# A change to a kernel

A Trainium2 kernel in Tile for eight cores. Each change is traced through the code before it is run; then its result is given, and at the end why.

## The inputs

From the reference program:

~~~python
D_MODEL = 1024
BATCH = 1
SEQ = 512
DEPTH = 2
CHUNK = 64
Q_BLOCK = 128
CONV_K = 4
EPS = 1e-6
GLA_HEADS = 4
GLA_DK = 64
GLA_DV = 128
GLA_QK = GLA_HEADS * GLA_DK
GLA_WIDTH = GLA_HEADS * GLA_DV
GLA_GATE_RANK = 16
GLA_GATE_TEMP = 16.0
DIFF_HEADS = 4
DIFF_DH = 64
DIFF_DV = 2 * DIFF_DH
DIFF_QK = DIFF_HEADS * 2 * DIFF_DH
DIFF_WIDTH = DIFF_HEADS * DIFF_DV
MIX_WIDTH = GLA_WIDTH + DIFF_WIDTH
GLA_CONV_WIDTH = 2 * GLA_QK + GLA_WIDTH
SPLIT_SIZES = (GLA_QK, GLA_QK, GLA_WIDTH, GLA_GATE_RANK, GLA_WIDTH,
               DIFF_QK, DIFF_QK, DIFF_WIDTH, DIFF_WIDTH)
IN_WIDTH = 2 * GLA_QK + 2 * GLA_WIDTH + GLA_GATE_RANK + 2 * DIFF_QK + 2 * DIFF_WIDTH
DEPTH_2 = 1
CHUNK_2 = 128
A_WIDTH = D_MODEL
A_HEADS = 8
A_HEAD_DIM = A_WIDTH // A_HEADS
B_WIDTH = D_MODEL
B_GROUPS = 16
B_GROUP_DIM = B_WIDTH // B_GROUPS
CONV_WIDTH = 3
D_FF = ((8 * D_MODEL // 3 + 127) // 128) * 128
N_IN = 2 * A_WIDTH + 3 * B_WIDTH + 2 * D_MODEL
_drawn_inputs = setup_float32
def setup_float32(seed=0):
    out = dict(first_inputs(seed))
    for name, value in second_inputs(seed + 1).items():
        if name != "x":
            out[name + "_2"] = value
    return out
def setup_float32(seed=0):
    import zlib
    import numpy as np
    out = dict(_drawn_inputs(seed))
    spreads = {}
    factors = {'norm_g': 7.128,
     'w_gk': 3.165,
     'b_gk': 8.0,
     'gla_norm_g': 8.0,
     'qn_g': 8.0,
     'kn_g': 8.0,
     'lam_q1': 5.909,
     'lam_k1': 4.574,
     'lam_q2': 4.798,
     'lam_k2': 6.183,
     'diff_norm_g': 8.0,
     'sgu_norm_2': 200.0,
     'sgu_b_2': 200.0,
     'ffn2_norm_2': 83.912,
     'ffn1_norm_2': 8.0,
     'ffn1_w_in_2': 2.867,
     'ffn1_w_out_2': 2.875,
     'mix_norm_2': 5.925}
    for name, (base, spread) in spreads.items():
        noise = np.random.default_rng([zlib.crc32(name.encode()), seed]).standard_normal(out[name].shape)
        drawn = base * np.exp(spread * noise) if base else spread * noise
        out[name] = __import__('jax').numpy.asarray(drawn.astype(out[name].dtype))
    for name, factor in factors.items():
        out[name] = (out[name] * factor).astype(out[name].dtype)
    return out
def setup_inputs():
    return {k: jnp.asarray(v).astype(jnp.bfloat16) for k, v in setup_float32(0).items()}
~~~

## The kernel

This version passes the check below. Parts that the changes do not touch are left out, as marked.

~~~python
import math
import concourse.bass as bass
from concourse import mybir
from concourse.masks import make_identity
AF = mybir.ActivationFunctionType
ALU = mybir.AluOpType
AX = mybir.AxisListType
F32, BF, F16 = mybir.dt.float32, mybir.dt.bfloat16, mybir.dt.float16
G8 = [list(range(8))]
ALL = ("core_a", "core_b", "hbm")
T = 512
SC1 = 1.0 / 16.0
H = 256
# ... lines 14 to 35 left out
class Ev:
    def __init__(self):
        self.t = None
class Sched:
    def __init__(self, slots, w=0.12, wp=0.12, we=0.12):
        self.free = {}
        self.w, self.wp, self.we = w, wp, we
        self.slots = {k: [0.0] * n for k, n in slots.items()}
# ... lines 44 to 56 left out
    def pick(self, chains):
        best = None
        for c in chains:
            op = c[4]
            t = c[3]
            if isinstance(op, Ev):
# ... lines 63 to 69 left out
            else:
                eng, dur, fn, acq, rel = op
                st = max(t, self.free.get("PE" if eng == "PB" else eng, 0.0))
                if any(len(self.slots[a]) < acq.count(a) for a in acq):
                    continue
                for a in acq:
                    st = max(st, sorted(self.slots[a])[acq.count(a) - 1])
                c2 = (st + (self.wp if eng == "PB" else self.we if eng == "PE" else self.w) * c[0], c[0], c[1], c, st)
# ... lines 78 to 80 left out
    def run(self, stop=None, until=None):
        drain = False
        while self.chains:
# ... lines 84 to 98 left out
            if isinstance(op, Ev) or len(op) == 2:
# ... lines 100 to 111 left out
def O(eng, dur, fn, acq=None, rel=None):
    return (eng, dur, fn, acq or "", rel or "")
def kernel(tc, ins, outs):
    nc = tc.nc
    out = outs[0]
    PE, ACT, DVE, POOL, SP = nc.tensor, nc.scalar, nc.vector, nc.gpsimd, nc.sync
    ET = mybir.EngineType
    SET_LE = "natural_log_exp_and_others"
    with tc.sbuf_pool(name="sb", bufs=1) as pool, tc.psum_pool(name="ps", bufs=1) as pp, tc.manual_schedule(
        engines={ET.Activation, ET.SP, ET.PE, ET.DVE, ET.Pool}
    ):
        uid = [0]
        def sb(shape, dt=F32, tag=None, bufs=1):
            uid[0] += 1
            nm = f"{tag or 't'}_{uid[0]}"
# ... lines 127 to 135 left out
        def psB(shape=(128, 512), dt=F32):
            uid[0] += 1
            return pp.tile(list(shape), dt, name=f"pb{uid[0]}", tag="B", bufs=3)
# ... lines 139 to 143 left out
        def xchg(*items):
            with tc.collective(replica_groups=G8, shared_outs=[o for o, _, _ in items], sems=len(items)) as cc:
# ... lines 146 to 149 left out
                for n, (o, _, _) in enumerate(items):
                    cc.wait_inc(cc.sems[n], incs[n], acquire=[o])
        x_tok = sb([128, 4, 1024], BF, tag="xtok")
        def load_x(c):
            SP.dma_start(
# ... lines 155 to 158 left out
        SP.dma_start(out=rowsC[:], in_=ins["c"][0].rearrange("(k p) -> k p", p=128))
# ... lines 160 to 165 left out
        def load_ada(l, j):
            SP.dma_start(
# ... lines 168 to 173 left out
        def load_win(l, a=0, b=5):
# ... lines 175 to 181 left out
            for c0, n, off in offs[a:b]:
                SP.dma_start(
# ... lines 184 to 196 left out
        idb = sb([128, 128], BF)
        make_identity(nc, idb[:])
        id16 = sb([128, 128], F16)
        DVE.tensor_copy(id16[:], idb[:])
        ones_b = sb([128, 128], BF)
        DVE.memset(ones_b[:], 1.0)
# ... lines 203 to 223 left out
        upad = [sb([128, T + 3], F16) for _ in range(2)]
# ... lines 225 to 229 left out
        pc0 = psB([128, 16], BF)
        PE.transpose(pc0[:, 0:8], rowsC[:], idb[0:8, 0:8])
# ... lines 232 to 235 left out
        def sigm(dst, src, scale=-1.0):
            ACT.activation(dst, src, AF.Exp, scale=scale)
            ACT.activation(dst, dst, AF.Ln, bias=1.0)
            ACT.activation(dst, dst, AF.Exp, scale=-1.0)
# ... lines 240 to 247 left out
        def xtr(g, k2s):
            for k2 in k2s:
                pX = psA([128, 2, H], BF)
                for u in range(2):
                    k = 2 * k2 + u
                    for c in range(2):
                        PE.transpose(
                            pX[:, u, 128 * c : 128 * c + 128], x_tok[:, 2 * g + c, 128 * k : 128 * k + 128], idb[:]
                        )
                dst = xall[:, 2 * k2 : 2 * k2 + 2, H * g : H * g + H]
                if k2 % 2:
                    ACT.activation(dst, pX[:], AF.Copy)
# ... lines 260 to 267 left out
        pA = psB([128, 16], BF)
        PE.transpose(pA[:, 0:8], rowsA[:], idb[0:8, 0:8])
# ... lines 270 to 275 left out
        def ada(l, j):
            pm = psB([128, 2])
# ... lines 278 to 295 left out
        def c_ada(lj):
            for l, j in lj:
                pm = [None]
                def mm():
                    pm[0] = psB([128, 2])
                    for k in range(8):
                        PE.matmul(pm[0][:], wada[l][:, k, j, :], cv[:, k, :], start=(k == 0), stop=(k == 7))
                yield O("PE", 0.45, mm, "B")
                yield O("DVE", 0.07, lambda: DVE.tensor_copy(adat[:], pm[0][:]), None, "B")
# ... lines 305 to 330 left out
                    yield O("DVE", 0.07, lambda: DVE.tensor_copy(sh16[:, l : l + 1], mod[:, l, 0:1]))
        ada(0, 1)
        gsall = sb([128, 8, 1], F32)
        shall = [sb([128, 8, 1], F16) for _ in range(2)]
# ... lines 335 to 341 left out
        for half in range(2):
            cs = slice(64 * half, 64 * half + 64)
            SP.dma_start(out=rowsB[20:22, cs], in_=ins["qn_g"][:, :])
            SP.dma_start(out=rowsB[22:24, cs], in_=ins["kn_g"][:, :])
        SP.dma_start(out=rowsB[16:18, :], in_=ins["gla_norm_g"][:, :])
        SP.dma_start(out=rowsB[18:20, :], in_=ins["diff_norm_g"][:, :])
        for i, nm in enumerate(["lam_q1", "lam_k1", "lam_q2", "lam_k2"]):
            SP.dma_start(out=rowsB[26 + 2 * i : 28 + 2 * i, 0:64], in_=ins[nm][:, :])
        cw = ins["conv_w"]
        wgk = sb([16, 2, 128], BF)
        def load_wgk():
            for l in range(2):
                SP.dma_start(
# ... lines 355 to 357 left out
                SP.dma_start(out=rowsB[8 * l + 4 : 8 * l + 8, :], in_=cw[l, :, bass.ds(hd * 128 + 512, 128)])
            for half in range(2):
                cs = slice(64 * half, 64 * half + 64)
                SP.dma_start(out=rowsB[24:26, cs], in_=ins["b_gk"][:, bass.ds(hd * 64, 64)])
                SP.dma_start(
                    out=wgk[:, :, cs], in_=ins["w_gk"][:, :, bass.ds(hd * 64, 64)].rearrange("l r c -> r l c")
                )
            for i, nm in enumerate(["ffn1_norm_2", "mix_norm_2", "ffn2_norm_2"]):
                SP.dma_start(out=rowsB[34 + i : 35 + i, :], in_=ins[nm][:, :])
            SP.dma_start(out=rowsB[37:38, :], in_=ins["final_norm_2"][:].unsqueeze(0))
# ... lines 368 to 372 left out
        wo = [sb([128, 8, 128], BF) for _ in range(2)]
        def load_wo(l):
            SP.dma_start(out=wo[l][:], in_=ins["w_out"][l].rearrange("(k p) c -> p k c", p=128))
        xo = sb([128, 4, 128], BF)
        SP.dma_start(out=xo[:], in_=ins["x"][0, :, bass.ds(pid * 128, 128)].rearrange("(c p) d -> p c d", p=128))
# ... lines 378 to 391 left out
        def params():
            pC = psB([128, NB], BF)
            PE.transpose(pC[:], rowsB[:], idb[0:NB, 0:NB])
            DVE.tensor_copy(colB[:], pC[:])
        def c_par_gla(ev):
            yield O("DVE", 0.14, lambda: DVE.tensor_scalar(nwgk[:], wgk[:], -1.0, None, op0=ALU.mult))
            yield O("DVE", 0.07, lambda: DVE.tensor_scalar(nbgk[:], colB[:, 24:26], -1.0, None, op0=ALU.mult))
            def dg(l, j):
# ... lines 400 to 405 left out
                return O(
                    "ACT",
                    0.3,
                    lambda: ACT.activation(diag[:, l, j, :], id16[:], AF.Copy, scale=colB[:, 8 * l + j : 8 * l + j + 1]),
# ... lines 410 to 413 left out
            yield O("DVE", 0.07, lambda: DVE.tensor_scalar(gcol8[:], colB[:, 16:18], 0.125, None, op0=ALU.mult))
        def c_par_gla2():
            for j in range(8):
                yield O(
                    "ACT", 0.3, lambda: ACT.activation(diag[:, 1, j, :], id16[:], AF.Copy, scale=colB[:, 8 + j : 9 + j])
# ... lines 419 to 433 left out
        def c_par_diff2(ev):
# ... lines 435 to 448 left out
            def mm():
                pL[0] = psB([128, 4])
                PE.matmul(pL[0][:], ones_f[0:64, :], lamp[:], start=True, stop=True)
# ... lines 452 to 475 left out
        def scale_hi(t):
            cs = slice(128 * t, 128 * t + 128)
            for k in range(8):
                if t == 2:
                    ACT.activation(whi[:, k, cs], win[0][:, k, cs], AF.Copy, scale=gsall[:, k, :])
# ... lines 481 to 494 left out
        pss0 = psB()
        tmp = [sb([128, T], F32, tag="mz", bufs=4) for _ in range(4)]
        bias = sb([128, 4], F32, tag="bias", bufs=2)
        bias_ps = psB([128, 4])
        rB = None
        for t in range(2):
# ... lines 501 to 509 left out
            if t == 0:
                for k in range(8):
                    PE.matmul(pss0[:], ones_b[:], sqx[:, k, :], start=(k == 0), stop=(k == 7))
                ln0 = sb([128, T], F32, tag="w5")
                ACT.activation(ln0[:], pss0[:], AF.Ln, scale=1.0 / 1024.0, bias=cst[:, 2:3])
                rB = sb([128, T], F32, tag="rB0")
                ACT.activation(rB[:], ln0[:], AF.Exp, scale=-0.5)
# ... lines 517 to 528 left out
        def late0(S, evt):
# ... lines 530 to 534 left out
                    def mm():
                        if q == 0:
                            p[0] = psA()
                        for k in (2 * q, 2 * q + 1):
                            PE.matmul(
                                p[0][:],
                                whi[:, k, 128 * t : 128 * t + 128],
                                xall[:, k, :],
                                start=(k == 0),
                                stop=(k == 7),
                            )
                    yield O("PE", 0.53, mm, "A" if q == 0 else None)
                e = yield O("DVE", 0.6, lambda: DVE.tensor_tensor(tmp[t][:], p[0][:], rB[:], op=ALU.mult), None, "A")
                evt[t][0].t = evt[t][1].t = e
            def misc():
                yield from c_ada([(0, 2), (1, 1), (1, 0), (1, 2)])
            def xt():
                p = [None]
                def mm():
                    p[0] = psB([128, 512], BF)
                    for c in range(4):
                        PE.transpose(p[0][:, 128 * c : 128 * c + 128], xo[:, c, :], idb[:])
                yield O("PE", 0.45, mm, "B")
                yield O("ACT", 0.6, lambda: ACT.activation(xT0[:], p[0][:], AF.Copy), None, "B")
# ... lines 559 to 562 left out
        def c_sigm(buf, prio=0):
            yield O("ACT", 0.52, lambda: ACT.activation(buf, buf, AF.Exp, scale=-1.0))
            yield O("ACT", 0.52, lambda: ACT.activation(buf, buf, AF.Ln, bias=1.0))
            yield O("ACT", 0.52, lambda: ACT.activation(buf, buf, AF.Exp, scale=-1.0))
        def c_tail(po, zt, zbias, zs, gcol, osc, og, evo, evz, evdone, ts):
            sq, zsg, ln = ts
            yield evo
            yield O("ACT", 0.3, lambda: ACT.activation(sq[:], po[0], AF.Square, scale=osc))
            p = [None]
            def mm():
                p[0] = psB([128, H])
                PE.matmul(p[0][:], ones_b[:], sq[:], start=True, stop=True)
            yield O("PE", 0.2, mm, "B")
            yield evz
            yield O("DVE", 0.4, lambda: DVE.scalar_tensor_tensor(zsg[:], zt, zbias, zs, op0=ALU.add, op1=ALU.mult))
# ... lines 578 to 582 left out
            yield O(
                "ACT",
                0.36,
                lambda: ACT.activation(ln[:], p[0][:], AF.Ln, scale=1.0 / 128.0, bias=cst[:, 2:3]),
# ... lines 587 to 589 left out
            yield O("ACT", 0.31, lambda: ACT.activation(ln[:], ln[:], AF.Exp, scale=-0.5))
            t = yield O("DVE", 0.34, lambda: DVE.tensor_tensor(og, ln[:], zsg[:], op=ALU.mult))
# ... lines 592 to 604 left out
        def arm_tiles():
# ... lines 606 to 611 left out
            d["s16"] = [sb([64, 4, 128], F16, tag="gS16", bufs=2) for _ in range(2)]
            d["rc"] = [sb([128, 2], F32, tag="drc", bufs=2) for _ in range(2)]
            d["D"] = [sb([128, 2, 128], F16, tag="dD", bufs=2) for _ in range(2)]
            d["aT"] = [sb([128, 4, 128], F16, tag="daT", bufs=2) for _ in range(2)]
            d["ts"] = [(tmpf("sq", dt=BF), tmpf("w0"), tmpf("w1")) for _ in range(2)]
            d["po"] = psP([128, 2, H])
            DVE.memset(d["po"][0:1, 0, 0:1], 0.0)
            d["b2"] = [sb([128, 1], F32) for _ in range(2)]
            return d
        def c_sigm(buf):
            yield O("ACT", 0.52, lambda: ACT.activation(buf, buf, AF.Exp, scale=-1.0))
            yield O("ACT", 0.52, lambda: ACT.activation(buf, buf, AF.Ln, bias=1.0))
            yield O("ACT", 0.52, lambda: ACT.activation(buf, buf, AF.Exp, scale=-1.0))
        def c_z(h, tmp, bias, evt, evz):
# ... lines 626 to 632 left out
            yield O("ACT", 0.31, lambda: ACT.activation(z, z, AF.Exp, scale=-1.0))
            yield O("ACT", 0.31, lambda: ACT.activation(z, z, AF.Ln, bias=1.0))
            evz.t = yield O("ACT", 0.31, lambda: ACT.activation(z, z, AF.Exp, scale=-1.0))
        def gla(S, ctx, l, tmp, bias, og, tl, pr):
            evt = [[Ev(), Ev()] for _ in range(4)]
            evc, evdf, evkv, evo, evz, evd = [[Ev(), Ev()] for _ in range(6)]
# ... lines 639 to 642 left out
            def g_gate(h):
# ... lines 644 to 646 left out
                    "DVE", 0.2, lambda: DVE.tensor_scalar(gl[:, hs_], tmp[2][0:16, hs_], bias[0:16, 2:3], None, op0=ALU.add)
                )
                py = [None]
                def mm():
                    py[0] = psA([128, H])
                    PE.matmul(py[0][:], nwgk[:, l, :], gl[:, hs_], start=True, stop=True)
# ... lines 653 to 681 left out
                evdf[h].t = yield O(
                    "ACT", 0.31, lambda: ACT.activation(df[64:128, hs_], df[64:128, hs_], AF.Exp, scale=1.0 / 16.0)
                )
                yield O(
                    "ACT", 0.1, lambda: ACT.activation(avA[0:64, n4], cs3[0:64, n4, 63], AF.Exp, scale=-1.0 / 16.0)
                )
            def g_conv(h):
# ... lines 689 to 701 left out
                def mm():
                    p[0] = psA([128, 2, H])
                    for t in range(2):
                        for j in range(4):
                            PE.matmul(
                                p[0][:, t, :],
                                diag[:, l, 4 * t + j, :],
                                upad[t][:, j + H * h : j + H * h + H],
                                start=(j == 0),
                                stop=(j == 3),
                            )
                yield O("PE", 1.2, mm, "A")
                s = sg[:, h, :].rearrange("p (t c) -> p t c", t=2)
                yield O("DVE", 0.6, lambda: DVE.tensor_scalar(s, p[0][:], -44.0, None, op0=ALU.max))
                yield from c_sigm(sg[:, h, :])
                evc[h].t = yield O(
                    "DVE", 0.6, lambda: DVE.tensor_tensor(qvA[:, :, hs_], p[0][:], s, op=ALU.mult), None, "A"
                )
            def g_kv(h):
# ... lines 721 to 729 left out
                def tr():
                    pT[0] = psB([128, 2, 192], F16)
# ... lines 732 to 739 left out
                    "DVE", 0.28, lambda: DVE.tensor_copy(kvA[:, 2 * h : 2 * h + 2, :], pT[0][:]), None, "B"
                )
            def g_states(h):
# ... lines 743 to 746 left out
                def um():
                    for _ in range(2):
                        pu.append(psB([64, 2, 128]))
# ... lines 750 to 760 left out
                def rd(n):
                    yield evs[h][n]
                    g = 4 * h + n
                    yield O("ACT", 0.2, lambda: ACT.activation(S16[:, n, :], Sst[:, g, :], AF.Copy))
# ... lines 765 to 790 left out
            evs = [[Ev() for _ in range(4)] for _ in range(2)]
            ctx.update(evt=evt, evd=evd)
            evpar = Ev()
# ... lines 794 to 821 left out
        def diff(S, ctx, l, tmp, bias, og, tl, pr):
            evt = [[Ev(), Ev()] for _ in range(4)]
            evq2, evqk, evv, evz, evo, evd = [[Ev(), Ev()] for _ in range(6)]
# ... lines 825 to 831 left out
                    yield O("DVE", 0.07, lambda: DVE.tensor_tensor(b2[:], bias[:, 0:1], gqk[:, l : l + 1], op=ALU.mult))
# ... lines 833 to 839 left out
            def g_norm(h):
# ... lines 841 to 857 left out
                def mm():
                    p[0] = psB()
                    PE.matmul(p[0][:], (blk if l else blkf)[:], sq, start=True, stop=True)
                yield O("PE", 0.43 if l else 1.7, mm, "B")
                yield O(
                    "ACT",
                    0.57,
                    lambda: ACT.activation(rr[:], p[0][:], AF.Ln, scale=1.0 / 64.0, bias=cst[:, 2:3]),
# ... lines 866 to 868 left out
                yield O("ACT", 0.52, lambda: ACT.activation(rr[:], rr[:], AF.Exp, scale=-0.5))
                yield evq2[h]
                dst = qk1[:, :, hs_] if l else rr3
                yield O("DVE", 0.36, lambda: DVE.tensor_tensor(dst[:, 0, :], t2[:, hs_], rr3[:, 0, :], op=ALU.mult))
# ... lines 873 to 879 left out
                if l == 0:
                    yield O("ACT", 0.55, lambda: ACT.activation(qk0[:, 0, :, hs_], rr3, AF.Copy))
# ... lines 882 to 887 left out
            def g_v(h):
# ... lines 889 to 891 left out
                    "DVE", 0.25, lambda: DVE.tensor_scalar(v16[:, hs_], tmp[2][:, hs_], bias[:, 2:3], None, op0=ALU.add)
                )
                pT = [None]
                def tr():
                    pT[0] = psB([128, 2, 128], F16)
# ... lines 897 to 900 left out
                    "DVE", 0.2, lambda: DVE.tensor_copy(vTs[l][:, 2 * h : 2 * h + 2, :], pT[0][:]), None, "B"
# ... lines 902 to 912 left out
                def mm():
                    ps[0] = psA()
                    pr = [(qk1[ms, 0, qs], qk1[ms, 1, 0:n])]
                    if l == 0:
                        pr = [(qk0[ms, a, 0, qs], qk0[ms, b, 1, 0:n]) for a, b in ((0, 0), (1, 0), (0, 1))]
                    for z, (a, b) in enumerate(pr):
                        PE.matmul(ps[0][:, 0:n], a, b, start=(z == 0), stop=(z == len(pr) - 1))
                    PE.matmul(ps[0][:, n - 64 : n], arow[:], nrow[:], start=False, stop=True, skip_group_check=True)
# ... lines 921 to 942 left out
            def g_av(i, evp):
# ... lines 944 to 950 left out
                    "DVE", 0.08, lambda: DVE.tensor_tensor(rc[:, 1:2], rc[:, 1:2], nlam[:, l : l + 1], op=ALU.mult)
# ... lines 952 to 957 left out
                def mm():
                    pa[0] = psB([128, 4, 128])
                    for j in range(i + 1):
                        for m in range(2):
                            PE.matmul(
                                pa[0][:, j, :],
                                prA[i][m][:, 128 * j : 128 * j + 128],
                                D[:, m, :],
                                start=(m == 0),
                                stop=(m == 1),
                            )
# ... lines 969 to 1002 left out
            evp = [[Ev(), Ev()] for _ in range(4)]
            evgq, evnl = Ev(), Ev()
# ... lines 1005 to 1026 left out
        def ffn_pieces(i):
            w = ins[f"ffn{i+1}_w_in_2"][0]
            w2 = ins[f"ffn{i+1}_w_out_2"][0]
            def p1(kh, gu):
                d = fw1[i][:, 4 * kh : 4 * kh + 4, 352 * gu : 352 * gu + 352]
                return d, lambda: SP.dma_start(
# ... lines 1033 to 1037 left out
            def p2(k):
                if k < 2:
                    return fw2[i][:, k, :], lambda: SP.dma_start(out=fw2[i][:, k, :], in_=w2[128 * k : 128 * k + 128, :])
                return fw2[i][0:96, 2, :], lambda: SP.dma_start(out=fw2[i][0:96, 2, :], in_=w2[256:352, :])
            return [p1(kh, gu) for kh in range(2) for gu in range(2)] + [p2(k) for k in range(3)]
        def load_wm(j):
            SP.dma_start(
# ... lines 1045 to 1048 left out
        def c_send(h, x32, gcol, D, prio, extra=()):
            xs = tmpf("xs", dt=F16)
            D["evx"], D["evs"] = Ev(), Ev()
            yield O("DVE", 0.26, lambda: DVE.tensor_scalar(xs[:], x32[:], gcol, None, op0=ALU.mult))
            sq = tmpf("sqx", dt=BF)
            r = sb([1, H], F32, tag="ssr", bufs=2)
            def ssq():
                p = [None]
                def mm():
                    p[0] = psB([1, H])
                    PE.matmul(p[0][:], ones_b[:, 0:1], sq[:], start=True, stop=True)
                yield O("PE", 0.15, mm, "B")
                yield O("ACT", 0.33, lambda: ACT.activation(r[:], p[0][:], AF.Copy), None, "B")
            yield O("ACT", 0.31, lambda: ACT.activation(sq[:], x32[:], AF.Square))
            yield from ssq()
# ... lines 1064 to 1069 left out
        def c_norm(D, sc, epscol):
            D["evr"] = Ev()
            yield D["evx"]
            p = [None]
            def mm():
                p[0] = psB([128, H])
                PE.matmul(p[0][:], ones_f[0:8, :], D["ss"][:], start=True, stop=True)
# ... lines 1077 to 1079 left out
            yield O(
                "ACT",
                0.36,
                lambda: ACT.activation(
                    r[:], p[0][:], AF.Ln, scale=sc * sc / 1024.0, bias=cst[:, epscol : epscol + 1]
# ... lines 1085 to 1088 left out
            D["evr"].t = yield O("ACT", 0.31, lambda: ACT.activation(r[:], r[:], AF.Exp, scale=-0.5))
        def c_wout(l, h, oa, xold, gcol, X, D, sc, epscol, prio):
            p = [None]
            def mm():
                p[0] = psA([128, H])
                for k in range(8):
                    PE.matmul(p[0][:], wo[l][:, k, :], oa[:, k, :], start=(k == 0), stop=(k == 7))
# ... lines 1096 to 1106 left out
            yield from c_send(h, xn, gcol, D, prio, extra)
        def then_norm(g, D, sc, epscol):
            yield from g
            yield from c_norm(D, sc, epscol)
        def send_ops(l, oa, xold, gcol, xn, bufs, e):
# ... lines 1112 to 1114 left out
                def mm():
                    if q == 0:
                        p[0] = psA([128, H])
                    for k in range(4 * q, 4 * q + 4):
                        PE.matmul(p[0][:], wo[l][:, k, :], oa[:, k, :], start=(k == 0), stop=(k == 7))
# ... lines 1120 to 1128 left out
            yield O("DVE", 0.26, lambda: DVE.tensor_scalar(xs[:], xn[:], gcol, None, op0=ALU.mult))
            p2 = [None]
            def mm2():
                p2[0] = psB([1, H])
                PE.matmul(p2[0][:], ones_b[:, 0:1], sq[:], start=True, stop=True)
            yield O("PE", 0.15, mm2, "B")
            e.t = yield O("ACT", 0.33, lambda: ACT.activation(r[:], p2[0][:], AF.Copy), None, "B")
        def send_bufs():
            return tmpf("xs", dt=F16), tmpf("sqx", dt=BF), sb([1, H], F32, tag="ssr", bufs=2)
        def send(D, bufs, *extra):
            xs, _, r = bufs
# ... lines 1140 to 1142 left out
            D["evx"] = Ev()
# ... lines 1144 to 1149 left out
        def embed(S, prio, t, l, *args):
            e = Ev()
            S.add(prio, send_ops(l, V["o"], *args, V["bufs"], e), t)
            return e
        X = [tmpf("xT", bufs=4) for _ in range(2)]
# ... lines 1155 to 1157 left out
        rb1 = [tmpf("rB", bufs=3) for _ in range(2)]
        def project(S, ctx, h, prio, t0):
            evr = Ev()
            if h == 0:
                ctx["evb"] = Ev()
            def norm():
                p = [None]
                def mm():
                    p[0] = psB([128, H])
                    PE.matmul(p[0][:], ones_f[0:8, :], D1[h]["ss"][:], start=True, stop=True)
                yield O("PE", 0.43, mm, "B")
                r = rb1[h]
                yield O(
                    "ACT",
                    0.36,
                    lambda: ACT.activation(
                        r[:], p[0][:], AF.Ln, scale=SC1 * SC1 / 1024.0, bias=cst[:, 0:1]
# ... lines 1175 to 1178 left out
                evr.t = yield O("ACT", 0.31, lambda: ACT.activation(r[:], r[:], AF.Exp, scale=-0.5))
            def bias_():
                bp = [None]
                def mm():
                    bp[0] = psB([128, 4])
                    for u in range(4):
                        for k in range(8):
                            PE.matmul(
                                bp[0][:, u : u + 1],
                                win[1][:, k, 128 * u : 128 * u + 128],
                                shall[1][:, k, :],
                                start=(k == 0),
                                stop=(k == 7),
                            )
# ... lines 1193 to 1198 left out
                        def mm():
                            if u == 0 and q == 0:
                                p[0] = psA([128, 2, H])
                            t = 2 * t2 + u
                            for k in range(4 * q, 4 * q + 4):
                                PE.matmul(
                                    p[0][:, u, :],
                                    win[1][:, k, 128 * t : 128 * t + 128],
                                    D1[h]["hs"][:, k, :],
                                    start=(k == 0),
                                    stop=(k == 7),
                                )
# ... lines 1211 to 1230 left out
        XN = [[None, None] for _ in range(4)]
        DN = [[dict(), dict()] for _ in range(4)]
        XN[0][0] = tmpf("xT", bufs=4)
        og = [sb([128, H], F16, tag="og", bufs=2) for _ in range(2)]
# ... lines 1235 to 1264 left out
        hid0 = sb([128, 2, 3, H], BF, tag="Vb")
        mgt = sb([128, 2, 2, H], F32, tag="W0")
        rbA = tmpf("rB", bufs=3)
        def first_in(S, prio, t0):
            evr = Ev()
            evh = [Ev() for _ in range(3)]
            def norm():
                p = [None]
                def mm():
                    p[0] = psB([128, H])
                    PE.matmul(p[0][:], ones_f[0:8, :], DN[0][0]["ss"][:], start=True, stop=True)
                yield O("PE", 0.43, mm, "B")
                yield O(
                    "ACT",
                    0.36,
                    lambda: ACT.activation(rbA[:], p[0][:], AF.Ln, scale=SC2 * SC2 / 1024.0, bias=cst[:, 1:2]),
# ... lines 1281 to 1283 left out
                evr.t = yield O("ACT", 0.31, lambda: ACT.activation(rbA[:], rbA[:], AF.Exp, scale=-0.5))
            def main(t):
                m = sizes[t]
                evu = Ev()
# ... lines 1288 to 1290 left out
                        def mm():
                            if gu == 0 and q == 0:
                                p[0] = psA([128, 2, H])
                            c0 = 352 * gu + 128 * t
                            for k in range(4 * q, 4 * q + 4):
                                PE.matmul(
                                    p[0][0:m, gu, :],
                                    fw1[0][:, k, c0 : c0 + m],
                                    DN[0][0]["hs"][:, k, :],
                                    start=(k == 0),
                                    stop=(k == 7),
                                )
# ... lines 1303 to 1307 left out
                yield evh[t]
                yield O("NOP", 0.0, lambda: None, None, "A")
            def tail(t, p, evu):
                m = sizes[t]
                yield evr
                if t == 2:
                    yield evh[0]
                g1, c = mgt[0:m, t % 2, 0, :], mgt[0:m, t % 2, 1, :]
                rb = rbA[0:m, :]
                yield O("DVE", 0.34, lambda: DVE.tensor_tensor(g1, p[0][0:m, 0, :], rb, op=ALU.mult), "M")
                yield O("DVE", 0.2, lambda: DVE.tensor_scalar(c, g1, -44.0, None, op0=ALU.max))
                yield O("ACT", 0.31, lambda: ACT.activation(c, c, AF.Exp, scale=-1.0))
                yield O("ACT", 0.31, lambda: ACT.activation(c, c, AF.Ln, bias=1.0))
                yield O("DVE", 0.34, lambda: DVE.tensor_tensor(g1, g1, rb, op=ALU.mult))
                yield O("ACT", 0.31, lambda: ACT.activation(c, c, AF.Exp, scale=-1.0))
                yield O("DVE", 0.34, lambda: DVE.tensor_tensor(g1, g1, c, op=ALU.mult))
                yield evu
                evh[t].t = yield O(
                    "DVE",
                    0.34,
                    lambda: DVE.tensor_tensor(hid0[0:m, 0, t, :], p[0][0:m, 1, :], g1, op=ALU.mult),
# ... lines 1329 to 1343 left out
        for _, f in ffn_pieces(0)[:4]:
# ... lines 1345 to 1349 left out
        for _, f in ffn_pieces(0)[4:]:
# ... lines 1351 to 1363 left out
        for i, nm in enumerate(["w_proj_a_2", "w_proj_b_2", "w_out_2"]):
            SP.dma_start(out=wpr[i], in_=ins[nm][0].rearrange("(k p) c -> p k c", p=128))
        ws_q = sb([128, 128], BF)
        SP.dma_start(out=ws_q[:], in_=ins["sgu_w_2"][0, 0])
        brow = sb([1, 128], BF)
        SP.dma_start(out=brow[:], in_=ins["sgu_b_2"][0])
        gsgu = sb([1, 128], BF)
        SP.dma_start(out=gsgu[:], in_=ins["sgu_norm_2"][0:1, bass.ds(pid * 128, 128)])
        cw2 = sb([3, 128], BF)
        SP.dma_start(out=cw2[:], in_=ins["conv_w_2"][0])
# ... lines 1374 to 1383 left out
        colC = sb([128, 4], F32)
        diag2 = sb([128, 3, 128], BF)
        tpad = sb([128, T + 2], BF)
        def c_mixpar():
            p = {}
            def mm():
                p["w"] = psB([128, 128], BF)
                PE.transpose(p["w"][:], ws_q[:], idb[:])
            def mm2():
                p["g"] = psB([128, 128])
                PE.matmul(p["g"][:], ones_b[0:1, :], gsgu[:], start=True, stop=True)
            def mm3():
                p["c"] = psB([128, 4], BF)
                PE.transpose(p["c"][:, 0:3], cw2[:], idb[0:3, 0:3])
            yield O("PE", 0.1, mm, "B")
            yield O("DVE", 0.13, lambda: DVE.tensor_copy(wsT[:], p["w"][:]), None, "B")
            yield O("PE", 0.1, mm2, "B")
            yield O("DVE", 0.2, lambda: DVE.tensor_copy(gB[:], p["g"][:]), None, "B")
            yield O("PE", 0.1, mm3, "B")
            yield O("DVE", 0.07, lambda: DVE.tensor_copy(colC[:, 0:3], p["c"][:, 0:3]), None, "B")
            for j in range(3):
                yield O(
                    "DVE",
                    0.17,
                    lambda: DVE.tensor_scalar(diag2[:, j, :], idb[:], colC[:, j : j + 1], None, op0=ALU.mult),
                )
            yield O("DVE", 0.02, lambda: DVE.memset(tpad[:, 0:1], 0.0))
            yield O("DVE", 0.02, lambda: DVE.memset(tpad[:, T + 1 : T + 2], 0.0))
        S = Sched({"A": 4, "B": 3, "P": 1, "Z": 4, "W": 2}, 0.05, 0.3, 0.0)
        def wait_key(d, key):
            yield (d, key)
        def c_ffn(i, h, Xo, Xn, Din, after):
            if not (i == 0 and h == 0):
                yield from wait_key(Din, "evx")
                yield Din["evx"]
            if len(ios) <= i:
                ffn_bufs()
            hid = hids[i][:, h]
            evh = [Ev() for _ in range(3)]
            def tailt(t, p, evu):
                m = sizes[t]
                yield from wait_key(Din, "evr")
                yield Din["evr"]
                rb = Din["rb"]
                z = sb([128, 2, H], F32, tag="mz", bufs=4)
                g1, c = z[0:m, 0, :], z[0:m, 1, :]
                yield O("DVE", 0.34, lambda: DVE.tensor_tensor(g1, p[0][0:m, 0, :], rb[0:m, :], op=ALU.mult), "Z")
                yield O("DVE", 0.2, lambda: DVE.tensor_scalar(c, g1, -44.0, None, op0=ALU.max))
                yield O("ACT", 0.31, lambda: ACT.activation(c, c, AF.Exp, scale=-1.0))
                yield O("ACT", 0.31, lambda: ACT.activation(c, c, AF.Ln, bias=1.0))
                yield O("DVE", 0.34, lambda: DVE.tensor_tensor(g1, g1, rb[0:m, :], op=ALU.mult))
                yield O("ACT", 0.31, lambda: ACT.activation(c, c, AF.Exp, scale=-1.0))
                yield O("DVE", 0.34, lambda: DVE.tensor_tensor(g1, g1, c, op=ALU.mult))
                yield evu
                evh[t].t = yield O(
                    "DVE",
                    0.34,
                    lambda: DVE.tensor_tensor(hid[0:m, t, :], p[0][0:m, 1, :], g1, op=ALU.mult),
                    None,
                    "ZA",
                )
            for t in range(3) if i or h else ():
                m = sizes[t]
                p = [None]
                for gu in range(2):
                    def mm():
                        if gu == 0:
                            p[0] = psA([128, 2, H])
                        c0 = 352 * gu + 128 * t
                        for k in range(8):
                            PE.matmul(
                                p[0][0:m, gu, :],
                                fw1[i][:, k, c0 : c0 + m],
                                Din["hs"][:, k, :],
                                start=(k == 0),
                                stop=(k == 7),
                            )
                    e = yield O("PB", 1.1, mm, "A" if gu == 0 else None)
                    if gu == 0:
                        evu = Ev()
# ... lines 1464 to 1472 stand in the diff
                dst = part[:, 2 * s2 : 2 * s2 + 2, :]
                if s2 % 2:
                    evp[s2].t = yield O("ACT", 0.48, lambda: ACT.activation(dst, p[0][:], AF.Copy), None, "A")
                else:
                    evp[s2].t = yield O("DVE", 0.6, lambda: DVE.tensor_copy(dst, p[0][:]), None, "A")
            for s2 in range(4):
                p = [None]
                def mm():
                    p[0] = psA([128, 2, H])
                    for u in range(2):
                        s = 2 * s2 + u
                        for t in range(3):
                            m = sizes[t]
                            PE.matmul(
                                p[0][:, u, :],
                                fw2[i][0:m, t, 128 * s : 128 * s + 128],
                                hid[0:m, t, :],
                                start=(t == 0),
                                stop=(t == 2),
                            )
                yield O("PB", 0.78, mm, "A")
                S.add(h + 4 * i, evac(s2, p), S.free["PE"])
# ... lines 1495 to 1500 stand in the diff
                p[0] = psP([128, H])
                for s in range(8):
                    PE.matmul(p[0][:], idb[:], red[:, s, :], start=(s == 0), stop=(s == 7))
            yield O("PE", 1.05, idm, "P")
            xn = tmpf("xT", bufs=4)
            Xn[h] = xn
            yield O(
                "DVE",
                0.4,
                lambda: DVE.scalar_tensor_tensor(xn[:], p[0][:], 0.5, Xo[h][:], op0=ALU.mult, op1=ALU.add),
                None,
                "P",
            )
            yield from after(h, xn)
        def send_after(gcol, Dn):
            def f(h, xn):
# ... lines 1517 to 1522 stand in the diff
                hids.append(sb([128, 2, 3, H], BF, tag="Vb"))
            ios.append((sb([128, 2, 8, H], BF, tag="xtok"), sb([128, 2, 8, H], BF, tag="hsq")))
        S.add(
            2, then_norm(c_wout(1, 1, oB, X[1][:], g2[:, 0:1], XN[0], DN[0][1], SC2, 1, 1), DN[0][1], SC2, 1), 0.0
        )
        S.add(1, c_mixpar(), 6.0)
        for h in range(2):
            S.add(h, c_ffn(0, h, XN[0], XN[1], DN[0][h], send_after(g2[:, 1:2], DN[1])), 1.2 + 2.0 * h)
        M = [dict(evt=Ev(), evya=Ev(), evyb=Ev(), evb=Ev(), evg=Ev()) for _ in range(2)]
        def bc2(t):
            return t[:].unsqueeze(1).to_broadcast([128, 2, H])
        def c_mixer(h):
            Din, m_ = DN[1][h], M[h]
            yield from wait_key(Din, "evx")
            yield Din["evx"]
            def pair(js, out):
                for u, j in enumerate(js):
                    def mm():
                        if u == 0:
                            out.append(psA([128, len(js), H]))
                        for k in range(8):
                            PE.matmul(
                                out[0][:, u, :], wm[:, k, j, :], Din["hs"][:, k, :], start=(k == 0), stop=(k == 7)
                            )
                    yield O("PB", 1.1, mm, "A" if u == 0 else None)
            def t_vu(p):
                yield from wait_key(Din, "evr")
                yield Din["evr"]
                z = sb([128, 2, H], F32, tag="mz", bufs=4)
                yield O(
                    "DVE", 0.6, lambda: DVE.tensor_tensor(z[:], p[0][:], bc2(Din["rb"]), op=ALU.mult), "Z", "A"
                )
                q = sb([128, 2, H], F32, tag=f"w{2+h}")
                yield O("ACT", 0.52, lambda: ACT.activation(q[:], z[:], AF.Square))
                yield O(
                    "DVE",
                    0.66,
                    lambda: DVE.scalar_tensor_tensor(q[:], q[:], 1.0 / GC, z[:], op0=ALU.add, op1=ALU.mult),
                )
                yield O("DVE", 0.34, lambda: DVE.tensor_scalar(q[:], q[:], -44.0 / GS, None, op0=ALU.max))
                yield O("ACT", 0.52, lambda: ACT.activation(q[:], q[:], AF.Exp, scale=-GS))
                yield O("ACT", 0.52, lambda: ACT.activation(q[:], q[:], AF.Ln, bias=1.0))
                yield O("ACT", 0.52, lambda: ACT.activation(q[:], q[:], AF.Exp, scale=-1.0))
                vu = sb([128, 2, H], F16, tag="gqv", bufs=2)
                yield O("DVE", 0.6, lambda: DVE.tensor_tensor(vu[:], z[:], q[:], op=ALU.mult), None, "Z")
                pv = [None]
                def tr():
                    pv[0] = psB([128, 2, 128], F16)
                    for c in range(2):
                        PE.transpose(pv[0][:, c, :], vu[:, 0, 128 * c : 128 * c + 128], id16[:])
                yield O("PE", 0.15, tr, "B")
                vT = sb([128, 2, 128], F16, tag="vT2", bufs=2)
                yield O("DVE", 0.2, lambda: DVE.tensor_copy(vT[:], pv[0][:]), None, "B")
                ssv = sb([128, 2], F32, tag="ssv", bufs=2)
                junk = sb([128, 128], F32, tag="junk")
                def sqs():
                    for c in range(2):
                        ACT.activation(junk[:], vT[:, c, :], AF.Square, accum_out=ssv[:, c : c + 1])
                yield O("ACT", 0.6, sqs)
                ssva = sb([128, 8, 2], F32, tag="ssva", bufs=2)
                yield O("X", 1.6, lambda: xchg((ssva[:], ssv[:], GA)))
                s = sb([128, 2], F32, tag="svs", bufs=2)
                yield O(
                    "DVE",
                    0.08,
                    lambda: DVE.tensor_reduce(s[:], ssva[:].rearrange("p r c -> p c r"), axis=AX.X, op=ALU.add),
                )
                yield O(
                    "ACT", 0.1, lambda: ACT.activation(s[:], s[:], AF.Ln, scale=1.0 / 1024.0, bias=cst[:, 2:3])
                )
                yield O("ACT", 0.1, lambda: ACT.activation(s[:], s[:], AF.Exp, scale=-0.5))
                vs = sb([128, 2, 128], BF, tag="vs", bufs=2)
                def vsm():
                    for c in range(2):
                        DVE.scalar_tensor_tensor(
                            vs[:, c, :], vT[:, c, :], s[:, c : c + 1], gB[:], op0=ALU.mult, op1=ALU.mult
                        )
                yield O("DVE", 0.4, vsm)
                pm = [None]
                def sg():
                    pm[0] = psB([128, H])
                    for c in range(2):
                        csl = slice(128 * c, 128 * c + 128)
                        PE.matmul(pm[0][:, csl], vs[:, c, :], wsT[:], start=True, stop=False)
                        PE.matmul(pm[0][:, csl], ones_b[0:1, :], brow[:], start=False, stop=True)
# ... lines 1608 to 1610 left out
                    "DVE", 0.34, lambda: DVE.tensor_tensor(ya[:], pm[0][:], vu[:, 1, :], op=ALU.mult), None, "B"
                )
                m_["ya"] = ya
            def t_cx(p):
                yield from wait_key(Din, "evr")
# ... lines 1616 to 1619 left out
                yield O("DVE", 0.34, lambda: DVE.tensor_tensor(c[:], p[0][:, 0, :], rb[:], op=ALU.mult), "W")
                yield O("DVE", 0.34, lambda: DVE.tensor_tensor(t[:], p[0][:, 1, :], rb[:], op=ALU.mult), None, "A")
# ... lines 1622 to 1628 left out
            def t_b(p):
                yield from wait_key(Din, "evr")
# ... lines 1631 to 1634 left out
                    "DVE", 0.34, lambda: DVE.tensor_tensor(b[:], p[0][:, 0, :], Din["rb"][:], op=ALU.mult), None, "A"
                )
            def t_g(p):
                yield from wait_key(Din, "evr")
# ... lines 1639 to 1642 left out
                    "DVE", 0.6, lambda: DVE.tensor_tensor(g[:], p[0][:], bc2(Din["rb"]), op=ALU.mult), None, "A"
                )
                yield O("DVE", 0.34, lambda: DVE.tensor_scalar(g[:], g[:], -44.0, None, op0=ALU.max))
                yield from c_sigm(g[:])
# ... lines 1647 to 1650 left out
            for js, f in order:
                p = []
                yield from pair(js, p)
                S.add(2 + h + (1 if f in (t_b, t_g) else 0), f(p), S.free["PE"])
        def c_conv(h):
# ... lines 1656 to 1659 left out
            def mm():
                p[0] = psB([128, H])
                for j in range(3):
                    PE.matmul(
                        p[0][:], diag2[:, j, :], tpad[:, H * h + j : H * h + j + H], start=(j == 0), stop=(j == 2)
                    )
            yield m_["evb"]
            yield O("PE", 0.35, mm, "B")
            yb = tmpf("yb", dt=BF)
            m_["yb"] = yb
            m_["evyb"].t = yield O(
                "DVE", 0.34, lambda: DVE.tensor_tensor(yb[:], p[0][:], m_["b"][:], op=ALU.mult), None, "B"
            )
        def c_merge(h):
            m_ = M[h]
            yield m_["evya"]
            yield m_["evyb"]
            g = {}
            def ex():
                g["a"], g["b"] = new_hs(BF), new_hs(BF)
                xchg((g["a"][:], m_["ya"][:], GA), (g["b"][:], m_["yb"][:], GA))
            yield O("X", 4.2, ex)
            p = [None]
            def mm():
                p[0] = psA([128, 2, H])
                for u, nm in enumerate("ab"):
                    for k in range(8):
                        PE.matmul(p[0][:, u, :], wpr[u][:, k, :], g[nm][:, k, :], start=(k == 0), stop=(k == 7))
            yield O("PE", 2.05, mm, "A")
            yield m_["evg"]
            mm_ = sb([128, 2, H], F32, tag="mz", bufs=4)
            yield O("DVE", 0.6, lambda: DVE.tensor_tensor(mm_[:], p[0][:], m_["g"][:], op=ALU.mult), "Z", "A")
            mg = tmpf("mgx", dt=BF)
            yield O("DVE", 0.34, lambda: DVE.tensor_tensor(mg[:], mm_[:, 0, :], mm_[:, 1, :], op=ALU.add), None, "Z")
            def ex2():
                g["m"] = new_hs(BF)
                xchg((g["m"][:], mg[:], GA))
            yield O("X", 2.6, ex2)
            def mo():
                p[0] = psA([128, H])
                for k in range(8):
                    PE.matmul(p[0][:], wpr[2][:, k, :], g["m"][:, k, :], start=(k == 0), stop=(k == 7))
            yield O("PE", 1.05, mo, "A")
            xn = tmpf("xT", bufs=4)
            XN[2][h] = xn
            yield O("DVE", 0.34, lambda: DVE.tensor_tensor(xn[:], p[0][:], XN[1][h][:], op=ALU.add), None, "A")
            yield from send_after(g2[:, 2:3], DN[2])(h, xn)
        for h in range(2):
            S.add(2 + h, c_mixer(h))
            S.add(2 + h, c_conv(h))
            S.add(2 + h, c_merge(h))
        def c_load():
            yield from wait_key(DN[0][1], "evr")
            yield DN[0][1]["evr"]
            for d, f in ffn_pieces(1):
                def g():
                    DVE.memset(d[0:1, ..., 0:1], 0.0)
                    f()
                yield O("DVE", 0.05, g)
                yield O("NOP2", 2.5, lambda: None)
        S.add(3, c_load())
        def fin(h, xf):
            sq = tmpf("sqx", dt=BF)
            gx = tmpf("ya", dt=BF)
            yield O("DVE", 0.2, lambda: DVE.tensor_scalar(gx[:], xf[:], colB[:, 37:38], None, op0=ALU.mult))
            yield O("ACT", 0.31, lambda: ACT.activation(sq[:], xf[:], AF.Square))
            p = {}
            def mm():
                p["f"] = psB([128, H], BF)
                for c in range(2):
                    PE.transpose(p["f"][:, 128 * c : 128 * c + 128], gx[:, 128 * c : 128 * c + 128], idb[:])
            def m2():
                p["s"] = psB([128, 2])
                for c in range(2):
                    PE.matmul(
                        p["s"][:, c : c + 1], sq[:, 128 * c : 128 * c + 128], ones_b[:, 0:1], start=True, stop=True
                    )
            yield O("PE", 0.15, mm, "B")
            yield O("PE", 0.1, m2, "B")
            pay = tmpf("yb", dt=BF)
            yield O("DVE", 0.2, lambda: DVE.tensor_copy(pay[:], p["f"][:]), None, "B")
            fp = sb([128, 2], F32, tag="ssv", bufs=2)
            yield O("DVE", 0.07, lambda: DVE.tensor_copy(fp[:], p["s"][:]), None, "B")
            def ex():
                p["fin"] = new_hs(BF)
# ... lines 1745 to 1750 stand in the diff
                0.08,
                lambda: DVE.tensor_reduce(s[:], p["fs"][:].rearrange("p r c -> p c r"), axis=AX.X, op=ALU.add),
            )
            yield O("ACT", 0.1, lambda: ACT.activation(s[:], s[:], AF.Ln, scale=1.0 / 1024.0, bias=cst[:, 2:3]))
            yield O("ACT", 0.1, lambda: ACT.activation(s[:], s[:], AF.Exp, scale=-0.5))
            oo = sb([128, 2, 8, 128], BF, tag=("wlo", "gsg")[h])
            def st(c):
# ... lines 1758 to 1771 stand in the diff
~~~

## The check

Each version is built for the chip and then run in the instruction-level simulator with its race detector on. The run must end, and the outputs must be finite and agree with the reference within bounds. A version can fail by a data race, a semaphore race, a deadlock, NaN or inf, wrong values, a read of memory that it has not written, or a refusal by the build. The simulator fills memory that was never written with NaN and refuses most reads of bytes that still belong to an earlier tile. Tile gives a tile its slot at its first write; tiles of one tag take their slots in the order in which the code first writes them, while other ready work may be reordered; a deadlock over slots is found when the kernel is built.

## Change 1, to the kernel above

~~~diff
--- before.py
+++ after.py
@@ -1464,9 +1464,13 @@
                         S.add(h + 4 * i, tailt(t, p, evu), e)
                     else:
                         evu.t = e
+            if i == 1 and h == 1:
+                yield from c_warm(8)
             if i or h:
                 for e in evh:
                     yield e
+            if i == 1 and h == 1:
+                evlast.t = evh[2].t
             part = ios[i][0][:, h]
             evp = [Ev() for _ in range(4)]
             def evac(s2, p):
@@ -1495,6 +1499,8 @@
             for e in evp:
                 yield e
             red = ios[i][1][:, h]
+            if i == 1 and h == 1:
+                yield from c_warm(12)
             yield O("X", 2.4, lambda: xchg((red[:], part[:], A2A)))
             p = [None]
             def idm():
@@ -1517,6 +1523,13 @@
                 yield from c_send(h, xn, gcol, Dn[h], h)
                 yield from c_norm(Dn[h], SC2, 1)
             return f
+        def c_warm(n):
+            def mm():
+                d = psB([128, H])
+                for _ in range(2 * n):
+                    PE.matmul(d[:, 0:128], idb[:], ones_b[:], start=True, stop=True)
+            yield O("PE", 0.15 * n, mm, "B", "B")
+        evlast = Ev()
         hids, ios = [hid0], []
         def ffn_bufs():
             if ios:
@@ -1745,6 +1758,8 @@
                 p["fs"] = sb([128, 8, 2], F32, tag="ssva", bufs=2)
                 xchg((p["fs"][:], fp[:], GA), (p["fin"][:], pay[:], GA))
             yield O("X", 2.6, ex)
+            if h == 0:
+                yield evlast
             s = sb([128, 2], F32, tag="svs", bufs=2)
             yield O(
                 "DVE",
@@ -1758,14 +1773,13 @@
                 def f():
                     r0 = 256 * h + 128 * c
                     src = p["fin"][:, :, 128 * c : 128 * c + 128]
-                    if c == 0:
-                        DVE.tensor_scalar(oo[:, c], src, s[:, c : c + 1], None, op0=ALU.mult)
-                    else:
-                        ACT.activation(oo[:, c], src, AF.Copy, scale=s[:, c : c + 1])
-                    SP.dma_start(out=out[0, r0 : r0 + 128, :], in_=oo[:, c].rearrange("p r f -> p (r f)"))
+                    DVE.tensor_scalar(oo[:, c], src, s[:, c : c + 1], None, op0=ALU.mult)
+                    (SP, ACT)[c].dma_start(
+                        out=out[0, r0 : r0 + 128, :], in_=oo[:, c].rearrange("p r f -> p (r f)")
+                    )
                 return f
-            yield O("ACT", 1.0, st(1))
-            yield O("DVE", 0.6, st(0))
+            yield O("DVE", 0.45, st(0))
+            yield O("DVE", 0.45, st(1))
         for h in range(2):
             S.add(4 + h, c_ffn(1, h, XN[2], XN[3], DN[2][h], fin))
         S.run()
~~~

### Trace

**Step 1. The hunks in order.**
- c_ffn, before the wait on `evh`: for i=1, h=1, `yield from c_warm(8)`, which takes one PSUM tile of tag "B". After that wait, `evlast.t = evh[2].t`.
- c_ffn, before the A2A exchange: for i=1, h=1, `c_warm(12)`, another "B" tile.
- New `c_warm(n)`: 2n matmuls into `d[:, 0:128]` from `idb` and `ones_b`. New `evlast = Ev()`.
- fin: after the exchange, for h=0, `yield evlast`, ahead of tile `s` (tag "svs").
- fin's store: both halves of `oo` are scaled on DVE. The c=1 DMA is issued from ACT instead of SP, and the two operations now run st(0), then st(1).

**Step 2. Names.** Is `c_warm` or `evlast` used before it exists? `c_ffn` is a generator function, and its text precedes both definitions. `S.add(... c_ffn(...))` and `S.run()` come after them. `evlast.t = ...` sets an attribute, so it makes no local name. `c_warm` binds `n` per call, and its `mm` is a separate closure that does not replace the `mm` or `p` of `c_ffn`. Every name resolves.

**Step 3. Operands of the warm matmuls.** `idb` is [128,128] BF, written by `make_identity`. `ones_b` is [128,128] BF, set by `DVE.memset(ones_b[:], 1.0)`. K is 128, M is 128 and N is 128, so the output is [128,128] fp32: 512 bytes per partition inside one 2 KiB bank. `d` is [128,256] fp32, 1 KiB. TensorE reads SBUF and writes PSUM, which is legal. Both inputs still serve later: `idm` uses `idb`, and fin's `m2` uses `ones_b`. Their bytes are not retired by then.

**Step 4. Accumulation state.** c_warm(8) issues 16 matmuls and c_warm(12) issues 24, each with `start=True, stop=True`. Can they spoil another group's bits? The Trainium skill's PSUM page gives the clear as the written bank across the written quadrants. A "B" tile is padded to a bank of its own, so no other live tile's group is in it. Later "B" users begin with `start=True` or with a transpose. Nobody reads `d`, so its unwritten columns 128–255 never reach a reader.

**Step 5. The slot of `d`.** Tag "B" has bufs=3, and the scheduler has `"B": 3`. The operation is `O("PE", 0.15 * n, mm, "B", "B")`: it acquires and releases one unit. `pick` skips it while `len(self.slots[a]) < acq.count(a)`, so it is emitted only when a unit is free by the emission model. The lines of `run` that pop and append slots are left out. Acquire and release in one operation already appears, as "Z" with "A" in t_vu, though not with one letter twice.

When `d` takes a slot, its first matmul must wait for the DVE or ACT reads of the earlier tile. Those were emitted when that unit was released. Could this be a circular wait? The reads precede `d` in the emitted code, so it points backwards. The next owner's first write is by PE after `d`'s matmuls, and TensorE's matmuls complete in program order. Neither a cycle nor a bank conflict follows.

**Step 6. c_warm(8) among held "A" slots.** At this point the three tails for t=0,1,2 may hold "A" units while waiting. The warm operation asks for "B" only. "B" holders in other chains, such as c_send and c_norm, release through their own ACT or DVE operations and need nothing from c_ffn(1,1). The chain proceeds to `for e in evh: yield e`.

**Step 7. Does `evlast` always get a value?** For i=1, h=1, `if i or h` is true, so the loop waits on evh[0], evh[1] and evh[2]; each `evh[t].t` is set by the last operation of its tail. `evlast.t` then copies a time that is already set. fin(0) is in chain c_ffn(1,0), fin(1) in chain c_ffn(1,1): separate entries added by `S.add(4 + h, ...)`. While fin(0) sits on `evlast`, does it hold a unit that chain 1 needs? "P" was released by the `xn` operation, and its two "B" units by the copies to `pay` and `fp`. The exchange has no acquire. It holds no scheduler unit, so chain 1 can reach the assignment.

**Step 8. SBUF tiles that live longer.** fin(0)'s `p["fs"]` (ssva, 2 buffers) and `p["fin"]` (from new_hs, whose depth is left out) now stay live until evlast. After fin(0), the only printed ssva user is fin(1); t_vu(0) and t_vu(1) precede the ffn input. For new_hs, the question is whether chain 1 still has an earlier write to make. Its merge tiles and DN[2][1]["hs"] come before its ffn matmuls, while chain 0 must first run its own nine to ten PE stages and an exchange before fin(0)'s. An inversion would need chain 1 to lag by that whole stretch; the depth that would settle it is not printed. Chain 1's next new_hs after evlast is in fin(1), after its own A2A, and fin(0)'s stores are ready to be emitted well before that.

**Step 9. Tile `s`.** It is created after the wait and first written by the reduce. The order on "svs" is t_vu(0), t_vu(1), fin(0), fin(1), with two buffers; the earlier pair is read out by `vsm` before the mixer ends. This stays unchanged in kind.

**Step 10. The stores.** For c=0 and c=1, `oo[:, c]` is [128,8,128], `src` is `p["fin"][:, :, 128c:128c+128]`, also [128,8,128], and the scalar `s[:, c:c+1]` is [128,1] fp32. The DVE form for c=1 equals the former c=0 form. The value is unchanged: fin times s. The removed ACT scaling carried the wait of ACT's DMA order only through Tile; now the DMA reads what DVE wrote, a tracked read after write.

Rows r0 = 0, 128, 256 and 384 are disjoint, so SP's and ACT's DMAs need no mutual order. The Trainium skill's DMA page names ACT as an HWDGE issuer, and the copy has no cast (as the previous SP copy had none) and no transpose.

**Step 11. ACT's queue.** For h=0, the DMA stands in ACT's stream behind the `Exp` producing `s`, and waits for DVE's st(1). DVE's st(1) needs `s` and `p["fin"]`, both emitted earlier. Later ACT work for fin(1) queues behind it and merely waits. No backward dependency arises, so it costs time only.

**Step 12. Weighing.** No printed line gives a race, an unwritten read, an illegal operand or a changed value. The riskiest new access is the warm write into a recycled "B" bank; the B acquire and Tile's tracked tile `d` close it. The remaining doubts are the unseen new_hs depth under the `evlast` hold and the unseen acquire-and-release handling. The forecast is a pass.

Verdict before the run: it passes the check (chance of passing: 84 in 100).

### Result

The version passed the check.

## Why change 1 passed

A near version deadlocked:

~~~text
concourse.bass_interp.DeadlockException: Deadlock detected!
Tile Vb_372_2431 (needed by I-2501, InstTensorTensor from kernel.py::1441) is waiting for a slot of tag 'Vb' of pool 'sb' (bufs=1); all of that tag's slots are held by Vb_127_526.
If the tiles on a line above must be live at the same time, raise bufs= for their tag or give some of them another tag.
Core 0, ins I-2504, InstTensorTensor from kernel.py::1434 deadlocked waiting for instruction I-2501, InstTensorTensor from kernel.py::1441 to start in instruction I-2504
Core 0, ins I-2506, InstTensorTensor from kernel.py::1704 deadlocked waiting for instruction I-2504, InstTensorTensor from kernel.py::1434 to start in instruction I-2506
[cut]
~~~

From that version to this one:

~~~diff
--- before.py
+++ after.py
@@ -1527,6 +1527,6 @@
             def mm():
                 d = psB([128, H])
-                for _ in range(n):
-                    PE.matmul(d[:], idb[:], hid0[:, 0, 0, :], start=True, stop=True)
+                for _ in range(2 * n):
+                    PE.matmul(d[:, 0:128], idb[:], ones_b[:], start=True, stop=True)
             yield O("PE", 0.15 * n, mm, "B", "B")
         evlast = Ev()
~~~

The change could most easily have broken on the operands that the filler matmuls keep alive. `hid0` has tag "Vb", and so has the tile that `ffn_bufs` appends to `hids`. The message gives that tag bufs=1.

The near version's filler read `hid0[:, 0, 0, :]`. It is emitted in c_ffn for i=1, h=1, before and after that half's `fw2` matmuls. The tails of the second feed-forward write `hids[1]`. The first such write needs the slot, which is free only once every reader of `hid0` is done, the filler included. The second filler, `c_warm(12)`, comes later in PE's order, behind its own half's `fw2` matmuls, which read `hids[1]`. So the write waits for the filler and the filler for the write. The message shows this: I-2501, which counting lines back from the diff's line 1464 makes the `hid[0:m, t, :]` write at line 1441, needs a Vb slot that `Vb_127_526` holds; I-2504 and I-2506 queue behind it.

Here `PE.matmul(d[:, 0:128], idb[:], ones_b[:], start=True, stop=True)` reads two constants that later work still reads (`idm`, and `m2` in fin). `hid0`'s last readers are then the first feed-forward's own matmuls, all emitted before the slot is needed. The deciding rule, that a slot stays held until its tile's last accessor, comes from the message and the code.

On a chip. No chip run of this version is shown, and a pass in the simulator leaves that open.

The trace in hindsight. The forecast was right. Step 3 decided it: both operands "serve later", so no retired tile is read; it does not name tag "Vb", and step 12 ranks the recycled "B" bank as riskiest instead.

Step 8 is false at "nine to ten PE stages and an exchange before fin(0)'s": chain 0 yields 6 + 4 + 1 + 2 = 13 PE operations before fin(0)'s exchange, ten of them before the A2A.

Step 10 is false at "carried the wait of ACT's DMA order": the removed code had no ACT DMA; `SP.dma_start` issued both stores.

Steps 5 and 8 rested on left-out lines, the slot handling in `run` and the depth behind new_hs. The pass settles for this build that neither causes a deadlock.

To carry over. When filler instructions are added late in a kernel, check each operand's tag and bufs: reading an earlier tile of a single-slot tag behind work that needs the next tile of that tag to be written makes a cycle where the engine's order is fixed, as `tc.manual_schedule` does here.
